# A change to a kernel

A Trainium2 kernel in Tile. Each change is traced through the code before it is run; then its result is given, and at the end why.

## The inputs

From the reference program:

~~~python
D_MODEL = 1024
BATCH = 1
SEQ = 256
DEPTH = 2
CTX_LEN = 256
GRID_W = 64
N_MOD = 9
D_FF = 2816
NORM_EPS = 1e-6
RWKV_HEAD = 64
D_RWKV = 3 * D_MODEL // 4
RWKV_HEADS = D_RWKV // RWKV_HEAD
DECAY_RANK = 64
ICLR_RANK = 64
GATE_RANK = 128
DECAY_SCALE = 0.606531
GN_EPS = 64e-5
D_FOURIER = D_MODEL // 4
FOURIER_GROUPS = 4
FOURIER_GROUP = D_FOURIER // FOURIER_GROUPS
D_A_IN = 3 * D_RWKV + DECAY_RANK + ICLR_RANK + GATE_RANK
D_EVEN_IN = D_A_IN + D_FOURIER
D_MIX_EVEN = D_RWKV + D_FOURIER
D_CONV = 3 * D_MODEL // 4
CONV_WIDTH = 31
POOL_WIDTHS = (2, 4, 8, 16)
D_POOL = D_MODEL // 4
POOL_GROUP = D_POOL // len(POOL_WIDTHS)
D_ODD_IN = 2 * D_CONV + D_POOL
D_MIX_ODD = D_CONV + D_POOL
kernel_name = 'hybrid_rwkv7_fnet_conformer_pool_dit'
_drawn_inputs = setup_inputs
def setup_inputs(seed: int = 0) -> dict:
    key = jax.random.key(seed)
    ks = iter(jax.random.split(key, 40))
    nrm = lambda shape, scale: scale * jax.random.normal(next(ks), shape, jnp.float32)
    ne, no = (DEPTH + 1) // 2, DEPTH // 2
    D = D_MODEL
    return {
        'x': nrm((BATCH, SEQ, D), 1.0),
        'c': nrm((BATCH, D), 1.0),
        'ctx': nrm((BATCH, CTX_LEN, D), 1.0),
        'c_ctx': nrm((D,), 1.0),
        'ada_w': nrm((DEPTH, D, N_MOD * D), 0.5 * D ** -0.5),
        'ada_b': nrm((DEPTH, N_MOD * D), 0.02),
        'norm_g': 1.0 + nrm((DEPTH, 3, D), 0.05),
        'ffn1_w_gu': nrm((DEPTH, D, 2 * D_FF), D ** -0.5),
        'ffn1_w_down': nrm((DEPTH, D_FF, D), D_FF ** -0.5),
        'ffn2_w_gu': nrm((DEPTH, D, 2 * D_FF), D ** -0.5),
        'ffn2_w_down': nrm((DEPTH, D_FF, D), D_FF ** -0.5),
        'e_w_in': nrm((ne, D, D_EVEN_IN), D ** -0.5),
        'e_mu': jax.random.uniform(next(ks), (ne, D_A_IN), jnp.float32),
        'e_w0': -1.0 + nrm((ne, 2, D_RWKV), 0.5),
        'e_w_up': nrm((ne, 2, DECAY_RANK, D_RWKV), DECAY_RANK ** -0.5),
        'e_a0': nrm((ne, 2, D_RWKV), 0.5),
        'e_a_up': nrm((ne, 2, ICLR_RANK, D_RWKV), ICLR_RANK ** -0.5),
        'e_g_up': nrm((ne, GATE_RANK, D_RWKV), GATE_RANK ** -0.5),
        'e_k_k': 1.0 + nrm((ne, D_RWKV), 0.1),
        'e_k_a': 1.0 + nrm((ne, D_RWKV), 0.1),
        'e_r_k': nrm((ne, D_RWKV), 0.1),
        'e_gn_w': 1.0 + nrm((ne, D_RWKV), 0.05),
        'e_gn_b': nrm((ne, D_RWKV), 0.02),
        'e_w_out': nrm((ne, D_MIX_EVEN, D), D_MIX_EVEN ** -0.5),
        'o_w_in': nrm((no, D, D_ODD_IN), D ** -0.5),
        'o_conv_w': nrm((no, CONV_WIDTH, D_CONV), CONV_WIDTH ** -0.5),
        'o_conv_b': nrm((no, D_CONV), 0.02),
        'o_cnorm_g': 1.0 + nrm((no, D_CONV), 0.05),
        'o_pool_w': nrm((no, len(POOL_WIDTHS), POOL_GROUP, POOL_GROUP), POOL_GROUP ** -0.5),
        'o_pool_scale': 1.0 + nrm((no, D_POOL), 0.1),
        'o_w_out': nrm((no, D_MIX_ODD, D), D_MIX_ODD ** -0.5),
        'final_g': 1.0 + nrm((D,), 0.05),
    }
def setup_inputs(seed=0):
    import zlib
    import numpy as np
    out = dict(_drawn_inputs(seed))
    spreads = {}
    factors = {'ctx': 4.215,
     'c_ctx': 6.139,
     'e_k_k': 7.934,
     'e_k_a': 2.699,
     'e_gn_w': 8.0,
     'e_gn_b': 31.376,
     'o_conv_b': 8.0,
     'o_cnorm_g': 6.484,
     'o_pool_scale': 4.614}
    for name, (base, spread) in spreads.items():
        noise = np.random.default_rng([zlib.crc32(name.encode()), seed]).standard_normal(out[name].shape)
        drawn = base * np.exp(spread * noise) if base else spread * noise
        out[name] = __import__('jax').numpy.asarray(drawn.astype(out[name].dtype))
    for name, factor in factors.items():
        out[name] = (out[name] * factor).astype(out[name].dtype)
    return out
~~~

## The kernel

This version passes the check below. Parts that the changes do not touch are left out, as marked.

~~~python
from contextlib import ExitStack
import numpy as np
import concourse.bass as bass
from concourse import mybir
F32 = mybir.dt.float32
F32R = mybir.dt.float32r
AF = mybir.ActivationFunctionType
ALU = mybir.AluOpType
AX = mybir.AxisListType
P = 128
D = 1024
KT = D // P
T = 256
DFF = 2816
FT = DFF // P
HF = FT // 2
NORM_EPS = 1e-6
CW = 64
NCH = T // CW
DR = 768
NP = DR // P
DECAY = 0.606531
GN_EPS = 64e-5
CONV = 31
C_IDENT, C_ONES, C_BD, C_HSEL, C_MASK, C_COEF, C_END = 0, 128, 256, 384, 416, 544, 544 + 8 * 65
def constants():
    c = np.zeros((P, C_END), np.float32)
    c[:, C_IDENT:C_IDENT + P] = np.eye(P, dtype=np.float32)
    c[:, C_ONES:C_ONES + P] = 1.0
    half = np.arange(P) // CW
    c[:, C_BD:C_BD + P] = half[:, None] == half[None, :]
    c[:, C_HSEL:C_HSEL + 2] = half[:, None] == np.arange(2)[None, :]
    s, t = np.arange(P) % CW, np.arange(CW)
    c[:, C_MASK:C_MASK + CW] = s[:, None] < t[None, :]
    c[:, C_MASK + CW:C_MASK + 2 * CW] = s[:, None] <= t[None, :]
    c[:, C_COEF:] = np.arange(8 * (CW + 1)) % (CW + 1) > 0
    return c
def dft():
    a = 2.0 * np.pi * np.outer(np.arange(CW), np.arange(CW)) / CW
    b = 2.0 * np.pi * np.outer(np.arange(T), np.arange(T)) / T
    z = np.zeros((P, 256 + 4 * T))
    for g in range(2):
        r = slice(g * CW, g * CW + CW)
        z[r, g * CW:g * CW + CW] = np.cos(a) / P
        z[r, P + g * CW:P + g * CW + CW] = np.sin(a) / P
    for i in range(2):
        z[:, 256 + i * T:256 + i * T + T] = np.cos(b[i * P:i * P + P])
        z[:, 256 + (2 + i) * T:256 + (2 + i) * T + T] = -np.sin(b[i * P:i * P + P])
    return z.astype(np.float32)
def pool_counts():
    t = np.arange(T)
    z = np.zeros((P, 2, T), np.float32)
    for g, w in enumerate((2, 4, 8, 16)):
        n = np.minimum(t + w - 1 - w // 2, T - 1) - np.maximum(t - w // 2, 0) + 1
        z[g % 2 * CW:g % 2 * CW + CW, g // 2, :] = 1.0 / n
    return z
def win_order():
    o = [18]
    for j in range(NP):
        o += [NP + j, 2 * NP + j, j]
    return o + [19, 20, 21]
def lay_out(a):
    def cols(v):
        return v.reshape(-1, P).T
    def tile_in(w):
        k, n = w.shape
        return w.reshape(k // P, P, n // P, P).transpose(2, 1, 0, 3)
    def tile_gu(w):
        return w.reshape(KT, P, 2, FT, P).transpose(3, 2, 1, 0, 4)
    def tile_down(w):
        return w.reshape(FT, P, KT, P).transpose(2, 1, 0, 3)
    d = {}
    d["tok"] = np.concatenate([a["x"][0], a["ctx"][0]], 0).T.reshape(KT, P, 2 * T).transpose(1, 0, 2)
# ... lines 74 to 89 left out
    up = np.concatenate([a["e_w_up"][0], a["e_a_up"][0]], 1)
    d["up"] = up.reshape(2, P, NP, P).transpose(2, 1, 0, 3)
    d["gup"] = a["e_g_up"][0].reshape(P, NP, P).transpose(1, 0, 2)
    es = [a["e_mu"][0], a["e_w0"][0].reshape(-1), a["e_a0"][0].reshape(-1)]
    es += [a["e_" + n][0] for n in ("k_k", "k_a", "r_k", "gn_w", "gn_b")]
    oo = [q for j in range(NP) for q in (j, NP + j)] + [12, 13]
    d["owin"] = tile_in(a["o_w_in"][0])[oo]
    d["owout"] = tile_in(a["o_w_out"][0])
    d["convw"] = a["o_conv_w"][0].T.reshape(NP, P, CONV).transpose(1, 0, 2)
    d["osmall"] = np.concatenate([cols(a["o_" + n][0]) for n in ("conv_b", "cnorm_g", "pool_scale")], 1)
    bw = np.zeros((2, P, P), np.float32)
# ... lines 101 to 105 left out
    d["esmall"] = np.concatenate([cols(v) for v in es], 1)
    return {k: np.ascontiguousarray(v) for k, v in d.items()}
class Net:
    def __init__(self, ctx, tc, ins, out):
        self.tc, self.nc, self.ins, self.out, self.ctx = tc, tc.nc, ins, out, ctx
        nc = self.nc
        pool = lambda name, bufs, **k: ctx.enter_context(tc.tile_pool(name=name, bufs=bufs, **k))
        self.keep = pool("keep", 1)
        self.wp = pool("wp", 2)
        self.ps = pool("ps", 2, space=bass.MemoryType.PSUM)
        self.n = 0
        self.cst = self.keep.tile([P, C_END], F32, name="cst")
# ... lines 118 to 120 left out
        self.small = self.keep.tile([P, ins["small"].shape[1]], F32, name="smallc")
        nc.gpsimd.dma_start(self.small, ins["small"])
        self.mhalf = self.keep.tile([P, 8], F32, name="mhalf")
        nc.vector.memset(self.mhalf, -0.5)
        self.jobs = []
    def nm(self, s):
        self.n += 1
        return f"{s}_{self.n}"
    def tmp(self, shape, tag, bufs=2):
        return self.keep.tile(shape, F32, tag=tag, name=self.nm(tag), bufs=bufs)
    def bank(self, tag, bufs=None):
        return self.ps.tile([P, 512], F32, tag=tag, name=self.nm(tag), **({"bufs": bufs} if bufs else {}))
    def weight(self, src):
        nc = self.nc
        k = src.shape[1]
        raw = self.wp.tile([P, KT, P], F32, tag="wraw", name=self.nm("wraw"), bufs=4)
        hi = self.hp.tile([P, KT, P], F32R, tag="whi", name=self.nm("whi"), bufs=2)
        lo = self.hp.tile([P, KT, P], F32R, tag="wlo", name=self.nm("wlo"), bufs=2)
        nc.sync.dma_start(raw[:, :k, :], src)
        with self.tc.high_priority():
            nc.scalar.copy(hi[:, :k, :], raw[:, :k, :])
            nc.vector.tensor_tensor(out=lo[:, :k, :], in0=raw[:, :k, :], in1=hi[:, :k, :].bitcast(F32), op=ALU.subtract)
        return hi, lo
    def mm3(self, ps, wh, wl, xh, xl, start, stop):
        mm = self.nc.tensor.matmul
        mm(ps, lhsT=wh, rhs=xh, start=start, stop=False)
        mm(ps, lhsT=wh, rhs=xl, start=False, stop=False)
        mm(ps, lhsT=wl, rhs=xh, start=False, stop=stop)
    def ada_setup(self):
        nc, ins = self.nc, self.ins
        cc = self.keep.tile([P, KT, 2], F32, name="ccol")
        nc.sync.dma_start(cc, ins["ccol"])
        self.cs = self.keep.tile([P, KT, 32], F32, name="ccs")
        nc.vector.memset(self.cs, 0.0)
        nc.scalar.activation(self.cs[:, :, 0:2], cc, AF.Silu)
        self.mod = {}
        for l, v in ((0, 0), (0, 1), (1, 0)):
            self.mod[l, v] = self.keep.tile([P, 72], F32, name=f"mod{l}{v}")
    def ada_first(self, b):
        nc = self.nc
        r = self.ap.tile([P, KT, 256], F32, tag="ada0", name=self.nm("ada0"), bufs=3)
        nc.sync.dma_start(r, self.ins["ada0"][b])
        ps = self.bank("misc")
# ... lines 164 to 167 left out
        sb = self.ap.tile([P, 256], F32, tag="ada1", name=self.nm("ada1"), bufs=2)
# ... lines 169 to 175 left out
    def ada_rows(self, pool, vecs):
        nc = self.nc
        self.ap = pool
        self.cb = {}
        for v in vecs:
            b = pool.tile([P, D], F32, name=self.nm("cb"))
            nc.gpsimd.dma_start(b, self.ins["crow"][v:v + 1, :].to_broadcast((P, D)))
            nc.scalar.activation(b, b, AF.Silu)
            self.cb[v] = b
    def ada_job(self, l, blk, vecs):
        nc = self.nc
        w = self.ap.tile([P, D], F32, tag="adaw", name=self.nm("adaw"), bufs=3)
        nc.gpsimd.dma_start(w, self.ins["adat"][l, blk])
        for v in vecs:
            junk = self.ap.tile([P, D], F32, tag="adaj", name=self.nm("adaj"), bufs=1)
            nc.vector.scalar_tensor_tensor(out=junk, in0=w, scalar=1.0, in1=self.cb[v], op0=ALU.mult,
                                           op1=ALU.mult, accum_out=self.mod[l, v][:, blk:blk + 1])
    def run_jobs(self, n):
        for _ in range(n):
            if self.jobs:
                self.jobs.pop(0)()
    def modcol(self, l, v, m, scale=None, g=None):
        nc = self.nc
        c = self.keep.tile([P, KT], F32, name=self.nm(f"mc{l}{v}{m}"))
        nc.vector.tensor_tensor(out=c, in0=self.mod[l, v][:, m * KT:(m + 1) * KT],
                                in1=self.small[:, (l * 9 + m) * KT:(l * 9 + m + 1) * KT], op=ALU.add)
        if scale is not None:
            nc.vector.tensor_scalar_mul(c, c, scale)
        if g is not None:
            nc.vector.scalar_tensor_tensor(out=c, in0=c, scalar=1.0, in1=g, op0=ALU.add, op1=ALU.mult)
        return c
    def normg(self, l, i):
        o = 144 + (l * 3 + i) * KT
        return self.small[:, o:o + KT]
    def stat(self, acc, hk, v, first):
        nc = self.nc
        s = acc[:, v * T:v * T + T]
        if first:
            nc.scalar.activation(s, hk, AF.Square)
            return
        sq = self.tmp([P, T], "sq")
        nc.scalar.activation(sq, hk, AF.Square)
        nc.vector.tensor_tensor(out=s, in0=s, in1=sq, op=ALU.add)
    def rstd(self, acc, n, dim, eps):
# ... lines 220 to 231 left out
        for i in range(m):
            nc.tensor.matmul(r[:, i * P:(i + 1) * P], lhsT=rs[:, i:i + 1].to_broadcast([P, P]),
                             rhs=self.ident, start=True, stop=True)
        return r
    def split(self, x, hi, lo):
        self.nc.scalar.copy(hi, x)
        self.nc.vector.tensor_tensor(out=lo, in0=x, in1=hi.bitcast(F32), op=ALU.subtract)
    def modulate(self, h, acc, ab, yh, yl, hp):
        nc = self.nc
        n = len(h) * T
        r = self.rstd(acc, n, D, NORM_EPS)
        for k in range(KT):
            t = hp.tile([P, n], F32, tag="hn", name=self.nm("hn"), bufs=2)
            for v in range(len(h)):
                s = slice(v * T, v * T + T)
                nc.vector.tensor_tensor(out=t[:, s], in0=h[v][:, k, :], in1=r[:, s], op=ALU.mult)
                nc.scalar.activation(t[:, s], t[:, s], AF.Identity, scale=ab[v][0][:, k:k + 1],
                                     bias=ab[v][1][:, k:k + 1])
            self.split(t[:, :n], yh[:, k, :n], yl[:, k, :n])
    def update(self, h, k, ps, gate, acc, last=True):
        nc = self.nc
        for v in range(len(h)):
            nc.vector.scalar_tensor_tensor(out=h[v][:, k, :], in0=ps[:, v * T:v * T + T],
                                           scalar=gate[v][:, k:k + 1], in1=h[v][:, k, :],
                                           op0=ALU.mult, op1=ALU.add)
            if last:
                self.stat(acc, h[v][:, k, :], v, k == 0)
    def ffn(self, w, h, yh, yl, gate, acc, hp, jobs):
# ... lines 260 to 262 left out
        for q, (f0, f1) in enumerate(parts):
            hh = hp.tile([P, KT, n], F32R, tag="hh", name=self.nm("hh"), bufs=1 if n > T else 3)
            hl = hp.tile([P, KT, n], F32R, tag="hl", name=self.nm("hl"), bufs=1 if n > T else 3)
            for f in range(f0, f1):
                self.run_jobs(jobs)
                pp = []
                for j in range(2):
                    wh, wl = self.weight(self.ins["gu"][w, f, j])
                    ps = self.bank("gu", 4)
                    for k in range(KT):
                        self.mm3(ps[:, :n], wh[:, k, :], wl[:, k, :], yh[:, k, :n], yl[:, k, :n],
                                 k == 0, k == KT - 1)
                    pp.append(ps)
                sg = hp.tile([P, n], F32, tag="sg", name=self.nm("sg"), bufs=2)
                nc.scalar.activation(sg, pp[0][:, :n], AF.Silu)
                hd = hp.tile([P, n], F32, tag="hd", name=self.nm("hd"), bufs=2)
                nc.vector.tensor_tensor(out=hd, in0=sg, in1=pp[1][:, :n], op=ALU.mult)
                self.split(hd, hh[:, f - f0, :], hl[:, f - f0, :])
            if n > T:
                self.down(w, h, gate, acc, [(f0, f1, hh, hl)], q == len(parts) - 1, jobs)
            else:
                parts_done = (parts_done if q else []) + [(f0, f1, hh, hl)]
        if n == T:
            self.down(w, h, gate, acc, parts_done, True, jobs)
    def down(self, w, h, gate, acc, parts, last, jobs):
        n = len(h) * T
        for k in range(KT):
            self.run_jobs(jobs)
            ps = self.bank("down", 2)
            for f0, f1, hh, hl in parts:
                wh, wl = self.weight(self.ins["down"][w, k][:, f0:f1, :])
                for f in range(f1 - f0):
                    self.mm3(ps[:, :n], wh[:, f, :], wl[:, f, :], hh[:, f, :], hl[:, f, :],
                             f0 + f == parts[0][0], f0 + f == parts[-1][1] - 1)
            self.update(h, k, ps, gate, acc, last)
    def even_params(self, mp):
        nc, ins = self.nc, self.ins
        self.mp = mp
        one = lambda shape, name: mp.tile(shape, F32, name=name)
        es = one([P, 74], "es")
        nc.sync.dma_start(es, ins["esmall"])
        self.mu_om, self.mu_hm = one([P, 20], "mu_om"), one([P, 20], "mu_hm")
        nc.vector.tensor_scalar(out=self.mu_om, in0=es[:, 0:20], scalar1=-1.0, scalar2=1.0, op0=ALU.mult, op1=ALU.add)
        nc.vector.tensor_scalar_mul(self.mu_hm, es[:, 0:20], 0.5)
        wa0 = one([P, 24], "wa0")
        nc.vector.tensor_scalar_mul(wa0, es[:, 20:44], 0.5)
        self.w0h, self.a0h = wa0[:, 0:12], wa0[:, 12:24]
        self.kk_c, ka_c, self.rk_c, self.gw_c, self.gb_c = (es[:, 44 + 6 * i:50 + 6 * i] for i in range(5))
        self.ka2, self.kab = one([P, NP], "ka2"), one([P, NP], "kab")
        nc.vector.tensor_scalar_mul(self.ka2, ka_c, 0.5)
        nc.vector.tensor_scalar(out=self.kab, in0=ka_c, scalar1=-0.5, scalar2=1.0, op0=ALU.mult, op1=ALU.add)
        self.hsel = self.cst[:, C_HSEL:C_HSEL + 32]
        self.bd = self.cst[:, C_BD:C_BD + P]
    def even_in(self, i, n, yh, yl):
        wh, wl = self.weight(self.ins["win"][i])
        ps = self.bank("down", 2)
        for k in range(KT):
            self.mm3(ps[:, :n], wh[:, k, :], wl[:, k, :], yh[:, k, :n], yl[:, k, :n], k == 0, k == KT - 1)
        return ps
    def shift(self, m, ps, z):
        nc, mp = self.nc, self.mp
        ns = z.shape[1]
        zp = mp.tile([P, 2, T + 2], F32, tag="zp", name=self.nm("zp"), bufs=1)
        nc.gpsimd.memset(zp[:, :ns, 0:T + 2:T + 1], 0.0)
        p3 = ps.rearrange("p (s t) -> p s t", s=2)[:, :ns, :]
        nc.scalar.copy(zp[:, :ns, 1:T + 1], p3)
        nc.scalar.activation(z, p3, AF.Copy, scale=self.mu_om[:, m:m + 1])
        s = self.f512()[:, :ns * T].rearrange("p (s t) -> p s t", s=ns)
        nc.vector.tensor_tensor(out=s, in0=zp[:, :ns, 0:T], in1=zp[:, :ns, 2:T + 2], op=ALU.add)
        nc.vector.scalar_tensor_tensor(out=z, in0=s, scalar=self.mu_hm[:, m:m + 1], in1=z, op0=ALU.mult, op1=ALU.add)
        return z
    def f512(self):
        return self.mp.tile([P, 512], F32, tag="f512", name=self.nm("f512"), bufs=4)
    def group(self, g, pool):
        t = lambda shape, tag, n=4: [pool.tile(shape, F32, tag=tag, name=self.nm(tag), bufs=n) for _ in range(n)]
        return {"g": g, "bk": t([P, 8, P], "bk"), "ar": t([P, NCH, 2, CW], "ar"), "ac": t([P, NCH, CW], "ac"),
                "A": t([P, 32, CW], "A", 1)[0], "v": [None] * 4, "bonus": [],
                "pc": self.mp.tile([P, 4, 8], F32, tag="pc", name=self.nm("pc"), bufs=2)}
    def project(self, w, h, o, gate, acc, hp):
        oh = hp.tile([P, KT, T], F32R, name=self.nm("oh"))
        ol = hp.tile([P, KT, T], F32R, name=self.nm("ol"))
        for k in range(KT):
            self.split(o[:, k, :], oh[:, k, :], ol[:, k, :])
        for k in range(KT):
            wh, wl = self.weight(self.ins[w][k])
            ps = self.bank("down", 2)
            for q in range(KT):
                self.mm3(ps[:, :T], wh[:, q, :], wl[:, q, :], oh[:, q, :], ol[:, q, :], q == 0, q == KT - 1)
            self.update(h, k, ps, gate, acc)
    def features(self, G, j, wa, kz, vz, rz):
        nc, mp, ins = self.nc, self.mp, self.ins
        c = lambda t: t[:, j:j + 1]
        up = mp.tile([P, 2, P], F32, tag="up", name=self.nm("up"), bufs=2)
# ... lines 356 to 358 left out
        ps = self.bank("misc")
# ... lines 360 to 363 left out
        for i in range(4):
            nc.tensor.transpose(pt[:, 32 * i:32 * i + 32], sb[0:32, P * i:P * i + P], self.ident[0:32, 0:32])
        mx = mp.tile([P, 4, 2], F32, tag="mx", name=self.nm("mx"), bufs=2)
        nc.vector.tensor_scalar_max(mx, pt[:, 0:128].rearrange("p (i q) -> p i q", i=4)[:, :, 0:2], 1e-24)
        inv = mp.tile([P, 4, 2], F32, tag="inv", name=self.nm("inv"), bufs=2)
        nc.gpsimd.tensor_tensor(out=inv, in0=mx, in1=self.mhalf.rearrange("p (i q) -> p i q", i=4), op=ALU.pow)
        pb = self.bank("misc")
        self.spread(pb, inv, 4)
        kk = mp.tile([P, 2, T], F32, tag="kk", name=self.nm("kk"), bufs=1)
        nc.vector.scalar_tensor_tensor(out=kk, in0=kz, scalar=c(self.kk_c),
                                       in1=pb.rearrange("p (s t) -> p s t", s=2), op0=ALU.mult, op1=ALU.mult)
        ms = []
        for d in range(2):
            x = (j % 2) * 2 + d
            rev = (lambda t: t[..., ::-1]) if d else (lambda t: t)
            ch = lambda t: t.rearrange("p s (c t) -> p s c t", c=NCH)
            pw, pa = self.bank("misc"), self.bank("misc")
            nc.tensor.matmul(pw, lhsT=up[0:64, d, :], rhs=wa[0:64].rearrange("p s t -> p (s t)"), start=True, stop=True)
            nc.tensor.matmul(pa, lhsT=up[64:128, d, :], rhs=wa[64:128].rearrange("p s t -> p (s t)"), start=True, stop=True)
            th, ath = self.f512(), self.f512()
            r3 = lambda t: t.rearrange("p (s t) -> p s t", s=2)
            q = d * NP + j
            nc.scalar.activation(rev(r3(th)), r3(pw), AF.Tanh, scale=0.5, bias=self.w0h[:, q:q + 1])
            nc.scalar.activation(rev(r3(ath)), r3(pa), AF.Tanh, scale=0.5, bias=self.a0h[:, q:q + 1])
            f = mp.tile([P, 8, CW + 1], F32, tag="ff", name=self.nm("ff"), bufs=1)
# ... lines 389 to 394 left out
            em = mp.tile([P, 8, CW + 1], F32, tag="em", name=self.nm("em"), bufs=1)
            ep = mp.tile([P, 8, CW + 1], F32, tag="ep", name=self.nm("ep"), bufs=1)
# ... lines 397 to 405 left out
            m1 = mp.tile([P, 2, T], F32, tag="m1", name=self.nm("m1"), bufs=2)
            nc.gpsimd.tensor_scalar(out=m1, in0=r3(ath), scalar1=c(self.ka2), scalar2=c(self.kab), op0=ALU.mult, op1=ALU.add)
            ms.append(m1)
            kd = self.f512()
            nc.gpsimd.tensor_tensor(out=r3(kd), in0=m1, in1=rev(kz), op=ALU.mult)
            nc.vector.tensor_tensor(out=bk[:, :, CW:], in0=c8(kd), in1=ep[:, :, 1:], op=ALU.mult)
            kr = ch(rev(kk))
            nc.gpsimd.tensor_tensor(out=G["ar"][x][:, :, 0, :], in0=kr[:, 0], in1=em[:, 0:NCH, 0:CW], op=ALU.mult)
            nc.gpsimd.tensor_tensor(out=G["ac"][x], in0=kr[:, 1], in1=em[:, NCH:, 0:CW], op=ALU.mult)
            nc.vector.tensor_tensor(out=G["ar"][x][:, :, 1, :], in0=ch(rev(rz))[:, 0], in1=em[:, 0:NCH, 1:], op=ALU.mult)
            G["v"][x] = vz
        t1, t2 = self.f512()[:, :T], self.f512()[:, :T]
        nc.gpsimd.tensor_tensor(out=t1, in0=ms[0][:, 0, :], in1=ms[1][:, 0, ::-1], op=ALU.add)
        nc.vector.scalar_tensor_tensor(out=t2, in0=rz[:, 0, :], scalar=c(self.rk_c), in1=kz[:, 0, :], op0=ALU.mult, op1=ALU.mult)
        nc.gpsimd.tensor_tensor(out=t1, in0=t1, in1=t2, op=ALU.mult)
        pc = self.bank("misc")
        nc.tensor.matmul(pc[:, :T], lhsT=self.bd, rhs=t1, start=True, stop=True)
        bonus = mp.tile([P, T], F32, tag="bonus", name=self.nm("bonus"), bufs=2)
        nc.vector.tensor_tensor(out=bonus, in0=pc[:, :T], in1=vz[:, 0, :], op=ALU.mult)
        G["bonus"].append(bonus)
    def spread(self, pb, v, n):
        for i in range(n):
            for q in range(2):
                self.nc.tensor.matmul(pb[64 * q:64 * q + 64, P * i:P * i + P], lhsT=v[:, i, q:q + 1].to_broadcast([P, CW]),
                                      rhs=self.ident, start=True, stop=True, tile_position=(0, 64 * q))
    def inverse(self, G):
        nc, mp = self.nc, self.mp
        mm = nc.tensor.matmul
        A = G["A"]
        for x in range(4):
            ps = self.bank("gu", 4)
            p3 = ps.rearrange("p (u t) -> p u t", u=8)
            for c in range(8):
                for hd in range(2):
                    r = slice(64 * hd, 64 * hd + 64)
                    an = G["ar"][x][r, c, 0, :] if c < NCH else G["ac"][x][r, c - NCH, :]
                    an = an.rearrange("p (b t) -> p b t", b=2)
                    for b in range(2):
                        o = 64 * hd + 32 * b
                        mm(p3[o:o + 32, c, :], lhsT=G["bk"][x][r, c, 32 * b:32 * b + 32],
                           rhs=an if b == 0 else an[:, ::-1, :], start=True, stop=True, tile_position=(64 * hd, o))
            nc.scalar.copy(A[:, 8 * x:8 * x + 8, :], p3)
        Y = mp.tile([P, 32, 32], F32, tag="Y", name=self.nm("Y"), bufs=1)
        Z = mp.tile([P, 32, 32], F32, tag="Z", name=self.nm("Z"), bufs=1)
        flat = lambda t: t.rearrange("p a b -> p (a b)")
        nc.vector.transpose(flat(Y), A[:, :, 0:32].rearrange("p u t -> p t u"))
        nc.scalar.activation(flat(Z), flat(Y), AF.Copy, scale=-1.0)
        nc.gpsimd.affine_select(out=flat(Z), in_=flat(Z), compare_op=ALU.is_gt, fill=0.0, base=0,
                                pattern=[[1, 32], [-1, 32]], channel_multiplier=0)
        nc.gpsimd.memset(flat(Z)[:, 0:1024:33], 1.0)
        for s in range(1, 31):
            n = 31 - s
            t = mp.tile([P, 256], F32, tag="sub", name=self.nm("sub"), bufs=1)
            t3 = t[:, :n * s].rearrange("p (a b) -> p a b", a=n)
            nc.vector.tensor_tensor(out=t3, in0=Y[:, s + 1:, s:s + 1].to_broadcast([P, n, s]),
                                    in1=Z[:, s:s + 1, 0:s].to_broadcast([P, n, s]), op=ALU.mult)
            nc.vector.tensor_tensor(out=Z[:, s + 1:, 0:s], in0=Z[:, s + 1:, 0:s], in1=t3, op=ALU.subtract)
        F = A
        Dt = mp.tile([P, 32, 32], F32, tag="Y", name=self.nm("Dt"), bufs=1)
        nc.vector.transpose(F[:, :, 0:32].rearrange("p u t -> p t u"), flat(Z))
        for hd in range(2):
            o = 64 * hd + 32
            nc.scalar.copy(F[o:o + 32, :, 32:], F[o:o + 32, :, 0:32])
            nc.gpsimd.memset(F[o:o + 32, :, 0:32], 0.0)
        nc.vector.transpose(Dt.rearrange("p u t -> p t u"), Z.rearrange("p t j -> p j t"))
        R1 = mp.tile([P, 32, 32], F32, tag="Z", name=self.nm("R1"), bufs=1)
        for i in range(2):
            ps = self.bank("gu", 4)
            p3 = ps.rearrange("p (u t) -> p u t", u=16)
            for u in range(16):
                for hd in range(2):
                    o = 64 * hd
                    mm(p3[o + 32:o + 64, u, :], lhsT=A[o:o + 32, 16 * i + u, 32:64], rhs=Dt[o:o + 32, 16 * i + u, :],
                       start=True, stop=True, tile_position=(o, o + 32))
            for hd in range(2):
                o = 64 * hd + 32
                nc.scalar.copy(R1[o:o + 32, 16 * i:16 * i + 16, :], p3[o:o + 32])
        for i in range(2):
            ps = self.bank("gu", 4)
            p3 = ps.rearrange("p (u t) -> p u t", u=16)
            for u in range(16):
                for hd in range(2):
                    o = 64 * hd
                    mm(p3[o:o + 32, u, :], lhsT=R1[o + 32:o + 64, 16 * i + u, :], rhs=F[o + 32:o + 64, 16 * i + u, 32:64],
                       start=True, stop=True, tile_position=(o + 32, o))
            for hd in range(2):
                o = 64 * hd
                nc.scalar.activation(F[o:o + 32, 16 * i:16 * i + 16, 32:64], p3[o:o + 32], AF.Copy, scale=-1.0)
        G["F"] = F
    def chain(self, G, mp):
        nc = self.nc
        mm = nc.tensor.matmul
        mask = self.cst[:, C_MASK:C_MASK + P]
        Ys = mp.tile([P, 4, NCH, CW], F32, tag="ys", name=self.nm("ys"), bufs=1)
        X = None
        F = G["F"].rearrange("p (x c) t -> p x c t", x=4)
        for step in range(8):
            s, c = (1, step) if step < 4 else (0, step - 4)
            ch = s * 4 + c
            UV = mp.tile([P, 4, 2, CW], F32, tag="UV", name=self.nm("UV"), bufs=2)
            ps = self.bank("gu", 4)
            p4 = ps.rearrange("p (x h i) -> p x h i", x=4, h=2)
            for x in range(4):
                v = G["v"][x][:, s, :]
                if x % 2:
                    vr = mp.tile([P, CW], F32, tag="vr", name=self.nm("vr"), bufs=2)
                    nc.gpsimd.tensor_copy(vr, v[:, ::-1][:, c * CW:c * CW + CW])
                else:
                    vr = v[:, c * CW:c * CW + CW]
                mm(ps[64:128, x * P:x * P + P], lhsT=vr, rhs=self.ident, start=True, stop=True, tile_position=(0, 64))
            nc.scalar.copy(UV[64:128], p4[64:128])
            BK = mp.tile([P, 4, P], F32, tag="BK", name=self.nm("BK"), bufs=2)
# ... lines 518 to 522 left out
            RG = mp.tile([P, 2, 4, P], F32, tag="RG", name=self.nm("RG"), bufs=2)
            for hd in range(2):
                r = slice(64 * hd, 64 * hd + 64)
                ps = self.bank("gu", 4)
                if s:
# ... lines 528 to 531 left out
                    nc.vector.tensor_tensor(out=RG[64:128, hd, :, 0:CW], in0=p3,
                                            in1=mask[64:128, 0:CW].unsqueeze(1).to_broadcast([64, 4, CW]), op=ALU.mult)
                else:
                    p3 = ps.rearrange("p (x t) -> p x t", x=4)
                    for x in range(4):
# ... lines 537 to 546 left out
            RH = mp.tile([P, 4, CW], F32, tag="RH", name=self.nm("RH"), bufs=2)
            nc.scalar.copy(RH, p3)
            if X is not None:
                ps = self.bank("down", 2)
                p3 = ps[:, :T].rearrange("p (x i) -> p x i", x=4)
                for x in range(4):
                    for hd in range(2):
                        o = 64 * hd
                        a = G["ac"][x][o:o + 64, c, :] if s else G["ar"][x][o:o + 64, c, 0, :]
                        mm(p3[o:o + 64, x, :], lhsT=a, rhs=X[o:o + 64, x, :], start=True, stop=True, tile_position=(o, o))
                nc.vector.tensor_tensor(out=RH, in0=p3, in1=RH, op=ALU.add)
# ... lines 558 to 566 left out
            if s == 0:
                ps = self.bank("gu", 4)
                p3 = ps[:, :T].rearrange("p (x i) -> p x i", x=4)
                for x in range(4):
                    rv = (lambda t: t[:, ::-1]) if x % 2 else (lambda t: t)
                    for hd in range(2):
                        o = 64 * hd
# ... lines 574 to 579 left out
            if step < 7:
# ... lines 581 to 585 left out
                        mm(p3[o:o + 64, x, :], lhsT=BK[:, x, o:o + 64], rhs=UV[:, x, hd, :], start=True, stop=True,
                           tile_position=(0, o))
                Xn = mp.tile([P, 4, CW], F32, tag="X", name=self.nm("X"), bufs=2)
                pcb = G["pc"][:, :, ch:ch + 1].to_broadcast([P, 4, CW])
                if X is None:
                    nc.vector.tensor_tensor(out=Xn, in0=p3, in1=pcb, op=ALU.mult)
                else:
                    xs = mp.tile([P, 4, CW], F32, tag="xs", name=self.nm("xs"), bufs=1)
                    nc.vector.tensor_tensor(out=xs, in0=p3, in1=X, op=ALU.add)
                    nc.vector.tensor_tensor(out=Xn, in0=xs, in1=pcb, op=ALU.mult)
                X = Xn
        done = []
        for q in range(2):
            y = mp.tile([P, T], F32, tag="yy", name=self.nm("yy"), bufs=2)
            nc.gpsimd.tensor_tensor(out=y.rearrange("p (c t) -> p c t", c=NCH), in0=Ys[:, 2 * q], in1=Ys[:, 2 * q + 1], op=ALU.add)
            done.append((2 * G["g"] + q, y, G["bonus"][q]))
        return done
    def rwkv_out(self, j, y, bonus, gs):
        nc, mp = self.nc, self.mp
        gup = mp.tile([P, P], F32, tag="gup", name=self.nm("gup"), bufs=2)
        nc.sync.dma_start(gup, self.ins["gup"][j])
        pm = self.bank("misc")
        nc.tensor.matmul(pm[:, :T], lhsT=self.bd, rhs=y, start=True, stop=True)
        yc = self.f512()[:, :T]
        nc.vector.scalar_tensor_tensor(out=yc, in0=pm[:, :T], scalar=-1.0 / CW, in1=y, op0=ALU.mult, op1=ALU.add)
        sq = self.f512()
        nc.scalar.activation(sq[:, :T], yc, AF.Square)
        ps = self.bank("misc")
        nc.tensor.matmul(ps[0:32, :T], lhsT=self.hsel, rhs=sq[:, :T], start=True, stop=True)
        sb = self.f512()
        nc.scalar.copy(sb[0:32, :T], ps[0:32, :T])
        pt = self.bank("misc")
        for i in range(2):
            nc.tensor.transpose(pt[:, 32 * i:32 * i + 32], sb[0:32, P * i:P * i + P], self.ident[0:32, 0:32])
        mx = mp.tile([P, 4, 2], F32, tag="mx", name=self.nm("mx"), bufs=2)
        nc.vector.tensor_scalar(out=mx[:, 0:2, :], in0=pt[:, 0:64].rearrange("p (i q) -> p i q", i=2)[:, :, 0:2],
                                scalar1=1.0 / CW, scalar2=GN_EPS, op0=ALU.mult, op1=ALU.add)
        inv = mp.tile([P, 4, 2], F32, tag="inv", name=self.nm("inv"), bufs=2)
        nc.gpsimd.tensor_tensor(out=inv[:, 0:2, :], in0=mx[:, 0:2, :],
                                in1=self.mhalf[:, 0:4].rearrange("p (i q) -> p i q", i=2), op=ALU.pow)
        pb = self.bank("misc")
        self.spread(pb, inv, 2)
        nc.vector.tensor_tensor(out=yc, in0=yc, in1=pb[:, :T], op=ALU.mult)
        nc.scalar.activation(yc, yc, AF.Identity, scale=self.gw_c[:, j:j + 1], bias=self.gb_c[:, j:j + 1])
        nc.gpsimd.tensor_tensor(out=yc, in0=yc, in1=bonus, op=ALU.add)
        pg = self.bank("misc")
        nc.tensor.matmul(pg[:, :T], lhsT=gup, rhs=gs, start=True, stop=True)
        nc.vector.tensor_tensor(out=self.o[:, j, :], in0=yc, in1=pg[:, :T], op=ALU.mult)
    def fourier(self, i, u, ft):
        nc, mp = self.nc, self.mp
# ... lines 636 to 642 left out
        for n in range(2):
            for m in range(2):
                nc.tensor.matmul(po[:, :T], lhsT=cs[:, n * T + m * P:n * T + m * P + P],
                                 rhs=ft[:, 256 + (2 * m + n) * T:256 + (2 * m + n) * T + T], start=q == 0, stop=q == 3)
                q += 1
        nc.vector.tensor_copy(self.o[:, NP + i, :], po[:, :T])
    def odd(self, yh, yl, o, mp):
        nc, ins = self.nc, self.ins
        os_ = mp.tile([P, 14], F32, name="osmall")
        nc.sync.dma_start(os_, ins["osmall"])
        cw = mp.tile([P, NP, CONV], F32, name="convw")
        nc.sync.dma_start(cw, ins["convw"])
        nc.vector.tensor_scalar_mul(cw, cw, 0.5)
        pw = mp.tile([P, 2, P], F32, name="poolw")
        nc.sync.dma_start(pw, ins["poolw"])
        pcnt = mp.tile([P, 2, T], F32, name="poolc")
        nc.sync.dma_start(pcnt, ins["poolc"])
        acc = mp.tile([P, T], F32, name="oacc")
        def win(i):
            wh, wl = self.weight(ins["owin"][i])
            ps = self.bank("down", 2)
            for k in range(KT):
                self.mm3(ps[:, :T], wh[:, k, :], wl[:, k, :], yh[:, k, :], yl[:, k, :], k == 0, k == KT - 1)
            return ps
        half = CONV // 2
        for j in range(NP):
            pa, pb = win(2 * j), win(2 * j + 1)
            th = mp.tile([P, T], F32, tag="oth", name=self.nm("oth"), bufs=2)
            nc.scalar.activation(th, pb[:, :T], AF.Tanh, scale=0.5)
            u = mp.tile([P, T + 2 * half], F32, tag="ou", name=self.nm("ou"), bufs=2)
# ... lines 673 to 683 left out
        for i in range(2):
            ps = win(2 * NP + i)
            pad = 16
            q = mp.tile([P, T + 2 * pad], F32, tag="oq", name=self.nm("oq"), bufs=1)
            nc.gpsimd.memset(q, 0.0)
            nc.scalar.copy(q[:, pad:pad + T], ps[:, :T])
            sm = mp.tile([P, T], F32, tag="osum", name=self.nm("osum"), bufs=1)
            cur, lo, n = q, 0, T + 2 * pad
            for lev in range(2 * i + 2):
                sh = 1 if lev == 0 else 1 << (lev - 1)
                back, fwd = (1, 0) if lev == 0 else (sh, sh)
                nxt = mp.tile([P, T + 2 * pad], F32, tag=f"os{lev}", name=self.nm("os"), bufs=1)
                a, b = lo + back, n - fwd
                nc.vector.tensor_tensor(out=nxt[:, a:b], in0=cur[:, a - back:b - back], in1=cur[:, a + fwd:b + fwd], op=ALU.add)
                cur, lo, n = nxt, a, b
                if lev >= 2 * i:
                    r = slice(64 * (lev - 2 * i), 64 * (lev - 2 * i) + 64)
                    nc.vector.tensor_tensor(out=sm[r], in0=nxt[r, pad:pad + T], in1=pcnt[r, i, :], op=ALU.mult)
            nc.vector.tensor_tensor(out=sm, in0=sm, in1=q[:, pad:pad + T], op=ALU.subtract)
            pp = self.bank("misc")
            nc.tensor.matmul(pp[:, :T], lhsT=pw[:, i, :], rhs=sm, start=True, stop=True)
            nc.scalar.activation(o[:, NP + i, :], pp[:, :T], AF.Copy, scale=os_[:, 12 + i:13 + i])
        r = self.rstd(acc, T, DR, NORM_EPS)
        for j in range(NP):
            nc.vector.tensor_tensor(out=o[:, j, :], in0=o[:, j, :], in1=r[:, :T], op=ALU.mult)
            nc.scalar.activation(o[:, j, :], o[:, j, :], AF.Silu, scale=os_[:, 6 + j:7 + j])
def body(tc, ins, out, upto=None):
    with ExitStack() as ctx:
        nc = tc.nc
        net = Net(ctx, tc, ins, out)
        net.ada_setup()
        spill = tc.dram_tile([P, KT, T], F32, name="spill")
        acc = net.keep.tile([P, 2 * T], F32, name="acc")
        with ExitStack() as yp:
            with tc.tile_pool(name="hc", bufs=1, side="right") as hcp:
                hc = hcp.tile([P, KT, T], F32, name="hctx")
                hl = hcp.tile([P, KT, T], F32, name="hlat")
                nc.gpsimd.dma_start(hl, ins["tok"][:, :, :T])
# ... lines 722 to 726 left out
                with tc.tile_pool(name="f1", bufs=1) as fp:
                    net.hp = fp
                    net.ada_rows(fp, (0, 1))
                    for b in range(KT):
                        net.ada_first(b)
                    ab = [(net.modcol(0, v, 1, g=net.normg(0, 0)), net.modcol(0, v, 0)) for v in range(2)]
                    net.jobs = [lambda m=m, k=k: net.ada_job(0, m * KT + k, (0, 1) if m < 5 else (0,))
                                for m in range(2, 9) for k in range(KT)]
                    yh = fp.tile([P, KT, 2 * T], F32R, name="yh")
                    yl = fp.tile([P, KT, 2 * T], F32R, name="yl")
# ... lines 737 to 741 left out
                if upto == "f1":
                    nc.sync.dma_start(out[:, :, :T], hl)
                    nc.sync.dma_start(out[:, :, T:], hc)
                    return
                ab = [(net.modcol(0, v, 4, g=net.normg(0, 1)), net.modcol(0, v, 3)) for v in range(2)]
                ypool = yp.enter_context(tc.tile_pool(name="ey", bufs=1))
                yh = ypool.tile([P, KT, 2 * T], F32R, name="eyh")
                yl = ypool.tile([P, KT, 2 * T], F32R, name="eyl")
                nc.gpsimd.dma_start(spill, hl)
                net.modulate(h, acc, ab, yh, yl, hcp)
            op = ctx.enter_context(ExitStack())
            ob = op.enter_context(tc.tile_pool(name="ob", bufs=1, side="right")).tile([P, KT, T], F32, name="ob")
            net.o = ob
            mx = op.enter_context(ExitStack())
            zp = mx.enter_context(tc.tile_pool(name="zz", bufs=1, side="right"))
            mp = mx.enter_context(tc.tile_pool(name="mix", bufs=1, side="right"))
            net.even_params(mp)
            net.hp = ypool
            order = win_order()
            z, G = {}, {}
            for i, m in enumerate(order):
                n = 1 if m < NP or m > 18 else 2
                ps = net.even_in(i, n * T, yh, yl)
                z[m] = zp.tile([P, n, T], F32, name=f"z{m}")
                if m < 20:
                    net.shift(m, ps, z[m])
                else:
                    nc.scalar.copy(z[m][:, 0, :], ps[:, :T])
                if m == 18:
                    nc.scalar.activation(z[m][0:64], z[m][0:64], AF.Tanh)
                if m == 19:
                    gs = z[m][:, 0, :]
                    nc.scalar.activation(gs, gs, AF.Tanh, scale=0.5)
                    nc.vector.tensor_scalar(out=gs, in0=gs, scalar1=0.5, scalar2=0.5, op0=ALU.mult, op1=ALU.add)
                if m in (0, 1):
                    if m == 0:
                        G[0] = net.group(0, mp)
                    net.features(G[0], m, z[18], z[NP + m], z[2 * NP + m], z[m])
                    if m == 1:
                        net.inverse(G[0])
        with tc.tile_pool(name="late", bufs=1) as lp:
            for g in range(3):
                if g:
                    for j in (2 * g, 2 * g + 1):
                        net.features(G[g], j, z[18], z[NP + j], z[2 * NP + j], z[j])
                    net.inverse(G[g])
                if g + 1 < 3:
                    G[g + 1] = net.group(g + 1, lp if g == 0 else mp)
                for j, y, bonus in net.chain(G[g], lp):
                    net.rwkv_out(j, y, bonus, gs)
            ft = lp.tile([P, 32 * CW], F32, tag="A", name="dftc", bufs=1)[:, :256 + 4 * T]
            nc.sync.dma_start(ft, ins["dft"])
            for i in range(2):
                net.fourier(i, z[20 + i][:, 0, :], ft)
        mx.close()
        hl = ctx.enter_context(tc.tile_pool(name="hl2", bufs=1)).tile([P, KT, T], F32, name="hlat2")
        nc.sync.dma_start(hl, spill)
        h = [hl]
        with tc.tile_pool(name="wo", bufs=1) as wo:
            net.hp = wo
            net.project("wout", h, ob, [net.modcol(0, 0, 5)], acc, wo)
        op.close()
        if upto == "h0_mix":
            nc.sync.dma_start(out, hl)
            return
        def half_ffn(l, i, w, jobs):
            o = 3 * (i // 2) * 2
            with tc.tile_pool(name=f"f{l}{i}", bufs=1) as fp:
                net.hp = fp
                net.ada_rows(fp, (0,))
                ab = [(net.modcol(l, 0, o + 1, g=net.normg(l, i)), net.modcol(l, 0, o))]
                yh = fp.tile([P, KT, T], F32R, name=f"yh{l}{i}")
                yl = fp.tile([P, KT, T], F32R, name=f"yl{l}{i}")
                net.modulate(h, acc, ab, yh, yl, fp)
                net.run_jobs(8)
                gate = [net.modcol(l, 0, o + 2, scale=0.5)]
                net.ffn(w, h, yh, yl, gate, acc, fp, jobs)
        net.jobs = [lambda m=m, k=k: net.ada_job(1, m * KT + k, (0,)) for m in range(9) for k in range(KT)]
        half_ffn(0, 2, 1, 1)
        if upto == "h0_f2":
            nc.sync.dma_start(out, hl)
            return
        half_ffn(1, 0, 2, 2)
        if upto == "h1_f1":
            nc.sync.dma_start(out, hl)
            return
        with tc.tile_pool(name="odd", bufs=1) as mp:
            net.hp = mp
            ab = [(net.modcol(1, 0, 4, g=net.normg(1, 1)), net.modcol(1, 0, 3))]
            yh, yl = mp.tile([P, KT, T], F32R, name="yho"), mp.tile([P, KT, T], F32R, name="ylo")
            net.modulate(h, acc, ab, yh, yl, mp)
            ob = mp.tile([P, KT, T], F32, name="oo")
            net.odd(yh, yl, ob, mp)
            net.project("owout", h, ob, [net.modcol(1, 0, 5)], acc, mp)
        if upto == "h1_mix":
            nc.sync.dma_start(out, hl)
            return
        half_ffn(1, 2, 3, 1)
        if upto == "h1_f2":
            nc.sync.dma_start(out, hl)
            return
        with tc.tile_pool(name="fin", bufs=1) as fp:
            r = net.rstd(acc, T, D, NORM_EPS)
            fg = net.small[:, 192:192 + KT]
            ot = fp.tile([P, KT, T], F32, name="ot")
# ... lines 847 to 851 left out
def kernel(**inputs):
# ... lines 853 to 857 left out
    ins = {k: nc.dram_tensor(f"in_{k}_dram", v.shape, mybir.dt.from_np(v.dtype), kind="ExternalInput").ap()
           for k, v in laid.items()}
    out = nc.dram_tensor("out_0_dram", (P, KT, T), F32, kind="ExternalOutput").ap()
# ... lines 861 to 863 left out
    o = r.results[0]["out_0_dram"]
    return np.ascontiguousarray(o.transpose(2, 1, 0).reshape(1, T, D))
~~~

## The check

Each version is built for the chip and then run in the instruction-level simulator with its race detector on. The run must end, and the outputs must be finite and agree with the reference within bounds. A version can fail by a data race, a semaphore race, a deadlock, NaN or inf, wrong values, a read of memory that it has not written, or a refusal by the build. The simulator fills memory that was never written with NaN and refuses most reads of bytes that still belong to an earlier tile. Tile gives a tile its slot at its first write; tiles of one tag take their slots in the order in which the code first writes them, while other ready work may be reordered; a deadlock over slots is found when the kernel is built.

## Change 1, to the kernel above

~~~diff
--- before.py
+++ after.py
@@ -322,7 +322,7 @@
     def shift(self, m, ps, z):
         nc, mp = self.nc, self.mp
         ns = z.shape[1]
-        zp = mp.tile([P, 2, T + 2], F32, tag="zp", name=self.nm("zp"), bufs=1)
+        zp = self.hp.tile([P, 2, T + 2], F32, tag="zp", name=self.nm("zp"), bufs=1)
         nc.gpsimd.memset(zp[:, :ns, 0:T + 2:T + 1], 0.0)
         p3 = ps.rearrange("p (s t) -> p s t", s=2)[:, :ns, :]
         nc.scalar.copy(zp[:, :ns, 1:T + 1], p3)
@@ -336,7 +336,7 @@
     def group(self, g, pool):
         t = lambda shape, tag, n=4: [pool.tile(shape, F32, tag=tag, name=self.nm(tag), bufs=n) for _ in range(n)]
         return {"g": g, "bk": t([P, 8, P], "bk"), "ar": t([P, NCH, 2, CW], "ar"), "ac": t([P, NCH, CW], "ac"),
-                "A": t([P, 32, CW], "A", 1)[0], "v": [None] * 4, "bonus": [],
+                "A": t([P, 32, CW], "A", 1)[0], "v": [None] * 4, "bonus": [], "y": [],
                 "pc": self.mp.tile([P, 4, 8], F32, tag="pc", name=self.nm("pc"), bufs=2)}
     def project(self, w, h, o, gate, acc, hp):
         oh = hp.tile([P, KT, T], F32R, name=self.nm("oh"))
@@ -372,6 +372,7 @@
         kk = mp.tile([P, 2, T], F32, tag="kk", name=self.nm("kk"), bufs=1)
         nc.vector.scalar_tensor_tensor(out=kk, in0=kz, scalar=c(self.kk_c),
                                        in1=pb.rearrange("p (s t) -> p s t", s=2), op0=ALU.mult, op1=ALU.mult)
+        yield
         ms = []
         for d in range(2):
             x = (j % 2) * 2 + d
@@ -414,15 +415,17 @@
             nc.gpsimd.tensor_tensor(out=G["ac"][x], in0=kr[:, 1], in1=em[:, NCH:, 0:CW], op=ALU.mult)
             nc.vector.tensor_tensor(out=G["ar"][x][:, :, 1, :], in0=ch(rev(rz))[:, 0], in1=em[:, 0:NCH, 1:], op=ALU.mult)
             G["v"][x] = vz
+            yield
         t1, t2 = self.f512()[:, :T], self.f512()[:, :T]
         nc.gpsimd.tensor_tensor(out=t1, in0=ms[0][:, 0, :], in1=ms[1][:, 0, ::-1], op=ALU.add)
         nc.vector.scalar_tensor_tensor(out=t2, in0=rz[:, 0, :], scalar=c(self.rk_c), in1=kz[:, 0, :], op0=ALU.mult, op1=ALU.mult)
         nc.gpsimd.tensor_tensor(out=t1, in0=t1, in1=t2, op=ALU.mult)
         pc = self.bank("misc")
         nc.tensor.matmul(pc[:, :T], lhsT=self.bd, rhs=t1, start=True, stop=True)
-        bonus = mp.tile([P, T], F32, tag="bonus", name=self.nm("bonus"), bufs=2)
+        bonus = mp.tile([P, T], F32, tag="bonus", name=self.nm("bonus"), bufs=4)
         nc.vector.tensor_tensor(out=bonus, in0=pc[:, :T], in1=vz[:, 0, :], op=ALU.mult)
         G["bonus"].append(bonus)
+        yield
     def spread(self, pb, v, n):
         for i in range(n):
             for q in range(2):
@@ -445,6 +448,7 @@
                         mm(p3[o:o + 32, c, :], lhsT=G["bk"][x][r, c, 32 * b:32 * b + 32],
                            rhs=an if b == 0 else an[:, ::-1, :], start=True, stop=True, tile_position=(64 * hd, o))
             nc.scalar.copy(A[:, 8 * x:8 * x + 8, :], p3)
+            yield
         Y = mp.tile([P, 32, 32], F32, tag="Y", name=self.nm("Y"), bufs=1)
         Z = mp.tile([P, 32, 32], F32, tag="Z", name=self.nm("Z"), bufs=1)
         flat = lambda t: t.rearrange("p a b -> p (a b)")
@@ -460,6 +464,8 @@
             nc.vector.tensor_tensor(out=t3, in0=Y[:, s + 1:, s:s + 1].to_broadcast([P, n, s]),
                                     in1=Z[:, s:s + 1, 0:s].to_broadcast([P, n, s]), op=ALU.mult)
             nc.vector.tensor_tensor(out=Z[:, s + 1:, 0:s], in0=Z[:, s + 1:, 0:s], in1=t3, op=ALU.subtract)
+            if s % 6 == 0:
+                yield
         F = A
         Dt = mp.tile([P, 32, 32], F32, tag="Y", name=self.nm("Dt"), bufs=1)
         nc.vector.transpose(F[:, :, 0:32].rearrange("p u t -> p t u"), flat(Z))
@@ -468,6 +474,7 @@
             nc.scalar.copy(F[o:o + 32, :, 32:], F[o:o + 32, :, 0:32])
             nc.gpsimd.memset(F[o:o + 32, :, 0:32], 0.0)
         nc.vector.transpose(Dt.rearrange("p u t -> p t u"), Z.rearrange("p t j -> p j t"))
+        yield
         R1 = mp.tile([P, 32, 32], F32, tag="Z", name=self.nm("R1"), bufs=1)
         for i in range(2):
             ps = self.bank("gu", 4)
@@ -492,6 +499,7 @@
                 o = 64 * hd
                 nc.scalar.activation(F[o:o + 32, 16 * i:16 * i + 16, 32:64], p3[o:o + 32], AF.Copy, scale=-1.0)
         G["F"] = F
+        yield
     def chain(self, G, mp):
         nc = self.nc
         mm = nc.tensor.matmul
@@ -594,12 +602,11 @@
                     nc.vector.tensor_tensor(out=xs, in0=p3, in1=X, op=ALU.add)
                     nc.vector.tensor_tensor(out=Xn, in0=xs, in1=pcb, op=ALU.mult)
                 X = Xn
-        done = []
+            yield
         for q in range(2):
             y = mp.tile([P, T], F32, tag="yy", name=self.nm("yy"), bufs=2)
             nc.gpsimd.tensor_tensor(out=y.rearrange("p (c t) -> p c t", c=NCH), in0=Ys[:, 2 * q], in1=Ys[:, 2 * q + 1], op=ALU.add)
-            done.append((2 * G["g"] + q, y, G["bonus"][q]))
-        return done
+            G["y"].append((2 * G["g"] + q, y, G["bonus"][q]))
     def rwkv_out(self, j, y, bonus, gs):
         nc, mp = self.nc, self.mp
         gup = mp.tile([P, P], F32, tag="gup", name=self.nm("gup"), bufs=2)
@@ -707,6 +714,12 @@
         for j in range(NP):
             nc.vector.tensor_tensor(out=o[:, j, :], in0=o[:, j, :], in1=r[:, :T], op=ALU.mult)
             nc.scalar.activation(o[:, j, :], o[:, j, :], AF.Silu, scale=os_[:, 6 + j:7 + j])
+def drive(gens, n):
+    while gens and n:
+        if next(gens[0], gens) is gens:
+            gens.pop(0)
+        else:
+            n -= 1
 def body(tc, ins, out, upto=None):
     with ExitStack() as ctx:
         nc = tc.nc
@@ -758,7 +771,7 @@
             net.even_params(mp)
             net.hp = ypool
             order = win_order()
-            z, G = {}, {}
+            z, G, first = {}, {}, []
             for i, m in enumerate(order):
                 n = 1 if m < NP or m > 18 else 2
                 ps = net.even_in(i, n * T, yh, yl)
@@ -776,18 +789,23 @@
                 if m in (0, 1):
                     if m == 0:
                         G[0] = net.group(0, mp)
-                    net.features(G[0], m, z[18], z[NP + m], z[2 * NP + m], z[m])
+                    first += [net.features(G[0], m, z[18], z[NP + m], z[2 * NP + m], z[m])]
                     if m == 1:
-                        net.inverse(G[0])
+                        first += [net.inverse(G[0])]
+                drive(first, 2)
+            drive(first, 1000)
         with tc.tile_pool(name="late", bufs=1) as lp:
             for g in range(3):
-                if g:
-                    for j in (2 * g, 2 * g + 1):
-                        net.features(G[g], j, z[18], z[NP + j], z[2 * NP + j], z[j])
-                    net.inverse(G[g])
-                if g + 1 < 3:
+                side = []
+                if g < 2:
                     G[g + 1] = net.group(g + 1, lp if g == 0 else mp)
-                for j, y, bonus in net.chain(G[g], lp):
+                    for j in (2 * g + 2, 2 * g + 3):
+                        side.append(net.features(G[g + 1], j, z[18], z[NP + j], z[2 * NP + j], z[j]))
+                    side.append(net.inverse(G[g + 1]))
+                for _ in net.chain(G[g], lp):
+                    drive(side, 3)
+                drive(side, 1000)
+                for j, y, bonus in G[g]["y"]:
                     net.rwkv_out(j, y, bonus, gs)
             ft = lp.tile([P, 32 * CW], F32, tag="A", name="dftc", bufs=1)[:, :256 + 4 * T]
             nc.sync.dma_start(ft, ins["dft"])
~~~

### Trace

1. Hunks in order.
 - `shift`: `zp` moves from `mp` to `self.hp`, tag "zp", [P, 2, 258] F32, bufs=1.
 - `group`: new key "y" holding a list.
 - `features`: becomes a generator that yields after `kk`, after each `d`, and after the bonus. Tag "bonus" goes from 2 to 4 buffers.
 - `inverse`: yields after each `x`, at s = 6, 12, 18, 24, 30, after `Dt`, and after `G["F"]`.
 - `chain`: yields at the end of each step; its results go to `G["y"]` instead of a returned list.
 - `drive`: new helper.
 - `body`, first loop: features and inverse of group 0 are queued in `first`, driven 2 yields per column block, then drained.
 - `body`, late loop: group g+1 is driven 3 yields per step of chain g, drained, then `rwkv_out` runs.

2. `zp` in `self.hp`. Which pool is that, and is it open? `net.hp = ypool` stands before the loop that calls `shift`, and `shift` has no other printed caller. `ypool` belongs to `yp`, whose block encloses the loop. Every byte read is written: the memset covers columns 0 and 257, and `nc.scalar.copy(zp[:, :ns, 1:T + 1], p3)` covers 1 to 256. The sum reads 0:256 and 2:258 after both. With bufs=1, the next `zp` waits for the previous sum, which is earlier in the code.

3. Space. `zp` costs 2*258*4 = 2064 bytes per partition. `mp` loses those and gains two more bonus buffers, 2*256*4 = 2048, so `mix` does not grow. In the even phase `ypool` holds eyh and eyl (16 KiB each), whi and wlo (two of 4 KiB each), and now about 2 KiB: about 50 KiB. The late pool, which stands beside the same `mix` after `ypool` closes, holds bk 16, ar 8, ac 4, A 8 KiB plus ys 4, UV 4, BK 4, RG 8, RH 2, X 2, xs 1, yy 2 KiB and vr: above 63 KiB. The late phase remains the larger of the two, and there `mix` is no bigger than in the passing version. The whole total cannot be formed, since parts of `__init__` are left out, but the tighter point does not grow.

4. `drive`. Is the end of a generator recognised? `next(gens[0], gens) is gens` returns the list itself only on exhaustion; the yields give None, so n falls by one. An exhausted generator is popped without using n. An empty list ends the loop, so `drive([], 3)` at g = 2 does nothing.

5. Counts. A `features` has 1 + 2 + 1 = 4 yields; `inverse` has 4 + 5 + 1 + 1 = 11. The first loop has 1 + 18 + 3 = 22 trips. Block 0 arrives at i = 3: yields 1-2 there, 3-4 at i = 4, exhaustion at i = 5. Block 1 arrives at i = 6 and gives 4 yields over i = 6, 7; at i = 8 it is popped and `inverse` starts, two yields per trip, ending by i = 14. The last trip, i = 21, finds nothing, and `drive(first, 1000)` finds an empty list. In the late loop the side list has 4 + 4 + 11 = 19 yields against 8*3 = 24 offered, so it ends within the chain; the drain guards it anyway.

6. Are inputs of the delayed generators ready? Arguments are evaluated at creation. At i = 3, z[18], z[6], z[12] and z[0] are all in the dictionary and written, with the Tanh on z[18][0:64] issued at i = 0. At i = 6, z[7], z[13], z[1] are. In the late loop all z exist. `inverse` reads `G["bk"]`, `ar`, `ac` when it is first advanced, after both features are exhausted, because `drive` advances only `gens[0]`. `chain` reads `G["F"]` at its first `next`: for g = 0 after the first drain, for g = 1 and 2 after the previous trip's `drive(side, 1000)`.

7. Slots live across yields: can a tag's next tile be written in the code before the last reader of the older one? With no slot of the tag free, that could deadlock.
 - features: `up` (2), `kk` (1) and `m1` (2) stay live, but only features writes these tags, and two features never interleave. `m1` has exactly two live.
 - f512 (4) is shared with `shift`. In the printed lines `ath` and `kd` are consumed before the yield that ends a `d`; `t1` and `t2` lie between two yields. Some readers around `ff`, `em`, `ep` are left out, yet those locals are re-created in each `d` and no printed line after a yield uses the older ones.
 - inverse: Y and Z stay live; only inverse writes those tags, and one inverse runs at a time. `Dt` takes Y's slot after the s loop's last read.
 - chain: Ys, UV, X and the rest are in `lp`, whose tags features and inverse do not use.
 - mx and inv are shared by `rwkv_out` and features, but `rwkv_out` comes after the side drain.

8. Group storage. Group 0 is in `mp`, group 1 in `lp`, group 2 in `mp` again. Group 2's bk, ar, ac and A are first written while chain(G[1]) is traced; all accessors of group 0's, the chain of g = 0, are already traced. `pc` has bufs=2: groups 0 and 1 occupy both, and group 2 takes the first after chain 0. The dftc tile in `lp` under tag "A" follows group 1's A, whose last reader is chain 1. No cycle appears.

9. Bonus. During chain 0, groups 0 and 1 need 2 + 2 = 4 live tiles; with the old 2, group 1's first would wait for `rwkv_out` of group 0, traced after the drain. The change to 4 removes that. The fifth and sixth, group 2's, are written in trip g = 1, after `rwkv_out` of g = 0 read the first two. `yy` (2) is written once chain's ninth `next` runs past the last yield, and read by `rwkv_out` in the same trip, before the next chain's pair.

10. PSUM. Tags are gu 4, down 2 and misc 2: 8 banks, the number the Trainium skill gives. Does an interleaving split an accumulation or hold a bank over a yield? `even_in` finishes its 24 matmuls and `shift` or the copy empties the bank before `drive`. In `inverse`, each gu bank is copied to A before its yield, and the later two loops hold no yield. In `features`, `pb` is consumed into `kk` before the yield, and pc into bonus. `chain` yields only at a step's end; X passes on in SBUF. Live tiles keep separate banks, so a matmul with start=True of the side work cannot clear another group's bits in a bank the chain is still using, the hazard that the Trainium skill's PSUM page describes.

11. Order of results. `G["y"]` gets (2g, y, bonus[0]) and (2g+1, y, bonus[1]), and bonuses are appended in j order since features run one after the other. `gs` is fixed at i = 19, before any `rwkv_out`. The arithmetic is untouched; lambdas such as `rev` are used within the same trip they are made in.

12. Weighing. No added yield leaves a tile needing a slot that a later traced reader holds, and no read precedes its write. The riskiest new access is group 1's bonus written while group 0's two are still live, closed by `bufs=4`. Next is `zp` in `ypool`, closed by `net.hp = ypool` and the enclosing block. What remains open is the left-out lines of features and chain and the unformed space total. The forecast is a pass.

Verdict before the run: it passes the check (chance of passing: 88 in 100).

### Result

The version passed the check.

## Why change 1 passed

A near version deadlocked:

~~~text
DeadlockException: Deadlock detected!
Tile gup_1329_7015 (needed by I-7016, InstDMACopy from kernel.py::613) is waiting for a slot of tag 'gup' of pool 'mix' (bufs=2); all of that tag's slots are held by gup_1056_5717, gup_1067_5747.
Tile wraw_1530_7986 (needed by I-7989, InstDMACopy from kernel.py::139) is waiting for a slot of tag 'wraw' of pool 'wp' (bufs=4); all of that tag's slots are held by wraw_1511_7848, wraw_1515_7881, wraw_1520_7916, wraw_1525_7951.
Tile bonus_882_4725 (needed by I-4726, InstTensorTensor from kernel.py::426) is waiting for a slot of tag 'bonus' of pool 'mix' (bufs=2); all of that tag's slots are held by bonus_631_3347, bonus_682_3557.
[cut]
~~~

From that version to this one:

~~~diff
--- before.py
+++ after.py
@@ -323,5 +323,5 @@
         nc, mp = self.nc, self.mp
         ns = z.shape[1]
-        zp = mp.tile([P, 2, T + 2], F32, tag="zp", name=self.nm("zp"), bufs=1)
+        zp = self.hp.tile([P, 2, T + 2], F32, tag="zp", name=self.nm("zp"), bufs=1)
         nc.gpsimd.memset(zp[:, :ns, 0:T + 2:T + 1], 0.0)
         p3 = ps.rearrange("p (s t) -> p s t", s=2)[:, :ns, :]
@@ -423,5 +423,5 @@
         pc = self.bank("misc")
         nc.tensor.matmul(pc[:, :T], lhsT=self.bd, rhs=t1, start=True, stop=True)
-        bonus = mp.tile([P, T], F32, tag="bonus", name=self.nm("bonus"), bufs=2)
+        bonus = mp.tile([P, T], F32, tag="bonus", name=self.nm("bonus"), bufs=4)
         nc.vector.tensor_tensor(out=bonus, in0=pc[:, :T], in1=vz[:, 0, :], op=ALU.mult)
         G["bonus"].append(bonus)
~~~

The change moves group g+1's `features` into the trace of `chain(G[g], lp)`. The place that could break is tag "bonus". Group 0's two tiles are read only in `rwkv_out`, by `in1=bonus`, traced after `drive(side, 1000)`. Group 1's two are written before that, between the steps of chain 0, so four are live. `bufs=4` gives each a slot; group 2's pair comes after `rwkv_out` of group 0.

The near version had `bufs=2` there. Its message says `bonus_882_4725` waits while `bonus_631_3347` and `bonus_682_3557` hold both slots. The rule that tiles of one tag are first written in code order comes from the check; that a slot is freed only after its tile's last access is how the pools release tiles, which the check does not state.

The cycle probably closes through tag "misc". Each group 1 `pc = self.bank("misc")` stays held until its bonus is written, so two fill both banks, and `pm = self.bank("misc")` in `rwkv_out` comes later in that tag's order. The cut message does not show this. The waits on `gup` and `wraw` are likely later work blocked behind it.

The other hunk moves `zp` into `self.hp`: `mix` gives up 2064 bytes and takes 2048. Whether larger "bonus" alone would fit was not run.

On a chip. No chip run of this version is shown, and a pass in the simulator leaves that open.

The trace in hindsight. The forecast was right. Step 9 decided it: 2 + 2 = 4 live tiles against the old 2, with group 0's readers traced after the drain. It did not follow how `rwkv_out` itself gets blocked.

Step 7 is false in "are in `lp`, whose tags features and inverse do not use": `lp` also holds group 1's bk, ar, ac and A, which those two write. Only chain's own tags are separate, so the conclusion stands.

The other counts hold: 4 and 11 yields, 19 against 24, 22 trips, 50 KiB, 63 KiB. Steps 3, 7 and 10 rested partly on left-out lines of `__init__`, `features` and `chain`; the pass settles those doubts for the build and simulator.

To carry over. When work for the next group is traced inside the current group's loop, count the live tiles of every tag whose readers come after that loop, and give the tag that many buffers. Check too which PSUM banks a blocked write would keep from those readers.
